# A change to a kernel

A Trainium2 kernel in Tile. Each change is traced through the code before it is run; then its result is given, and at the end why.

## The inputs

From the reference program:

~~~python
D_MODEL = 2048
BATCH = 1
SEQ = 256
DEPTH = 2
DEC_BATCH = 1
DEC_SEQ = 512
PAST_LEN = 128
N_BRANCH = 4
W_BR = D_MODEL // N_BRANCH
D_MIX = N_BRANCH * W_BR
H_GDN = 4
DK_GDN = W_BR // H_GDN
GDN_CONV = 5
GDN_CHUNK = 64
H_DIFF = 4
DV_DIFF = W_BR // H_DIFF
DQK_DIFF = DV_DIFF // 2
ROT_DIM = DQK_DIFF // 4
ROPE_THETA = 500000.0
Q_BLOCK = 128
CONV_W = 3
H_MEM = 4
D_MEM_HEAD = W_BR // H_MEM
N_MEM = 256
EPS = 1e-6
IN_SPLITS = (3 * W_BR, 2 * H_GDN, 2 * H_GDN, W_BR,
             W_BR, W_BR, W_BR, W_BR,
             W_BR, W_BR, W_BR, W_BR,
             W_BR, W_BR)
IN_COLS = sum(IN_SPLITS)
IN_SPLIT_IDX = tuple(int(i) for i in np.cumsum(IN_SPLITS)[:-1])
kernel_name = 'hybrid_gdn_diffattn_shortconv_memory_encoder'
_drawn_inputs = setup_inputs
def setup_inputs(seed: int = 0) -> dict:
    key = jax.random.key(seed)
    ks = jax.random.split(key, 20)
    nrm = jax.random.normal
    dt = jnp.exp(jax.random.uniform(ks[10], (DEPTH, 2, H_GDN), minval=math.log(1e-3), maxval=math.log(1e-1)))
    return {
        'x_prompt': nrm(ks[0], (BATCH, SEQ, D_MODEL), jnp.float32),
        'x_sample': nrm(ks[1], (DEC_BATCH, DEC_SEQ, D_MODEL), jnp.float32),
        'mem_prompt': nrm(ks[2], (BATCH, N_MEM, D_MODEL), jnp.float32),
        'mem_sample': nrm(ks[3], (DEC_BATCH, N_MEM, D_MODEL), jnp.float32),
        'norm_pre': 1.0 + 0.01 * nrm(ks[4], (DEPTH, D_MODEL), jnp.float32),
        'norm_post': 1.0 + 0.01 * nrm(ks[5], (DEPTH, D_MODEL), jnp.float32),
        'norm_mem': 1.0 + 0.01 * nrm(ks[6], (DEPTH, D_MODEL), jnp.float32),
        'w_in': nrm(ks[7], (DEPTH, D_MODEL, IN_COLS), jnp.float32) * D_MODEL ** -0.5,
        'gdn_conv': nrm(ks[8], (DEPTH, GDN_CONV, 3 * W_BR), jnp.float32) * GDN_CONV ** -0.5,
        'gdn_A_log': jnp.log(jax.random.uniform(ks[9], (DEPTH, 2, H_GDN), minval=1.0, maxval=16.0)),
        'gdn_dt_bias': jnp.log(jnp.expm1(dt)),
        'gdn_norm': 1.0 + 0.01 * nrm(ks[11], (DEPTH, DK_GDN), jnp.float32),
        'diff_lambda': 0.1 * nrm(ks[12], (DEPTH, 4, DQK_DIFF), jnp.float32),
        'diff_norm': 1.0 + 0.01 * nrm(ks[13], (DEPTH, DV_DIFF), jnp.float32),
        'conv_w': nrm(ks[14], (DEPTH, CONV_W, W_BR), jnp.float32) * CONV_W ** -0.5,
        'w_mem_kv': nrm(ks[15], (DEPTH, D_MODEL, 2 * W_BR), jnp.float32) * D_MODEL ** -0.5,
        'w_out': nrm(ks[16], (DEPTH, D_MIX, D_MODEL), jnp.float32) * D_MIX ** -0.5,
    }
def setup_inputs(seed=0):
    import zlib
    import numpy as np
    out = dict(_drawn_inputs(seed))
    spreads = {}
    factors = {'norm_pre': 2.798,
     'norm_post': 4.923,
     'norm_mem': 42.136,
     'gdn_norm': 189.685,
     'diff_norm': 200.0,
     'diff_lambda': 3.959}
    for name, (base, spread) in spreads.items():
        noise = np.random.default_rng([zlib.crc32(name.encode()), seed]).standard_normal(out[name].shape)
        drawn = base * np.exp(spread * noise) if base else spread * noise
        out[name] = __import__('jax').numpy.asarray(drawn.astype(out[name].dtype))
    for name, factor in factors.items():
        out[name] = (out[name] * factor).astype(out[name].dtype)
    return out
~~~

## The kernel

This version passes the check below. Parts that the changes do not touch are left out, as marked.

~~~python
import math
from contextlib import ExitStack
import numpy as np
import concourse.bass as bass
import concourse.tile as tile
from concourse import mybir
F32 = mybir.dt.float32
F32R = mybir.dt.float32r
I32 = mybir.dt.int32
AF = mybir.ActivationFunctionType
ALU = mybir.AluOpType
AX = mybir.AxisListType
PSUM = bass.MemoryType.PSUM
DRAM = bass.MemoryType.DRAM
P = 128
D = 2048
KT = D // P
NS, NP = 512, 256
T = NS + NP
NCH = T // P
DEPTH = 2
NMEM = 256
EPS = 1e-6
GROUPS = ((0, NS, 0, 4), (NS, NP, 4, 2))
COL = dict(aq=0, ak=512, av=1024, az=1552, bq=2064, bk=2576, bv=3088, bz=3600,
           cb=4112, cc=4624, cx=5136, cz=5648, mq=6160, mz=6672)
DECO, BETO = 1536, 1544
PARTS = dict(A=("ak", "aq", "av", "az"), B=("bq", "bk", "bv", "bz"), C=("cc", "cx", "cb", "cz"), M=("mq", "mz"))
def unit_order():
    u = [(p, h) for h in range(3) for g in "ABCM" for p in PARTS[g]]
    return u + [(p, 3) for p in PARTS["A"] + PARTS["B"] + ("cc", "cx", "mq", "mz", "cb", "cz")]
UNITS = unit_order()
UIDX = {u: i for i, u in enumerate(UNITS)}
NU = len(UNITS)
YORD = [0, 4, 8, 12, 1, 5, 9, 13, 2, 6, 10, 14, 3, 7, 15, 11]
NSLOT = 24
TICK = 0.6
class Job:
    def __init__(self, src, segs, out, done=None, ready=None, wscale=None, start=None):
        self.src, self.segs, self.out, self.done, self.ready = src, segs, out, done, ready
        self.wscale, self.start = wscale, start
        self.w = [None] * 4
class Task:
    def __init__(self, gen):
        self.gen, self.need, self.wait = gen, 0, 0
class Trunk:
    def __init__(self, ctx, tc, io):
        self.ctx, self.tc, self.nc, self.io = ctx, tc, tc.nc, io
        self.uid = 0
        self.cst = ctx.enter_context(tc.tile_pool(name="cst", bufs=1))
        self.hp = ctx.enter_context(tc.tile_pool(name="hp", bufs=KT))
        self.wp = ctx.enter_context(tc.tile_pool(name="wp", bufs=3))
        self.sm = ctx.enter_context(tc.tile_pool(name="sm", bufs=2))
        self.pp = ctx.enter_context(tc.tile_pool(name="pp", bufs=2, space=PSUM))
        self.ps = ctx.enter_context(tc.tile_pool(name="ps", bufs=4, space=PSUM))
        self.dr = ctx.enter_context(tc.tile_pool(name="dr", bufs=2, space=DRAM))
        self.tasks = []
        self.jobs = []
    def nm(self, s):
        self.uid += 1
        return f"{s}_{self.uid}"
    def small(self, m, tag, bufs=None):
        return self.sm.tile([P, m], F32, tag=tag, name=self.nm(tag), bufs=bufs)
    def psl(self):
        return self.ps.tile([P, 512], F32, tag="s", name=self.nm("s"))
    def ppt(self):
        return self.pp.tile([P, 1024], F32, tag="pp", name=self.nm("pp"))
    def sc(self, name="t"):
        return self.wk.tile([P, 774], F32, tag="t", name=self.nm(name), bufs=NSLOT)
    def sc3(self, name="t"):
        return self.sc(name)[:, :T].rearrange("p (n c) -> p n c", n=NCH)
    def hslot(self, g):
        return self.hp.tile([P, 2, GROUPS[g][1]], F32R, tag=f"h{g}", name=self.nm(f"h{g}"))
    def spawn(self, gen, front=False):
        t = Task(gen)
        if front:
            self.tasks.insert(0, t)
        else:
            self.tasks.append(t)
    def tick(self):
        room = 4
        for t in list(self.tasks):
            if t.wait > 0:
                t.wait -= 1
                continue
            if t.need > room:
                continue
            room -= t.need
            try:
                r = next(t.gen)
            except StopIteration:
                self.tasks.remove(t)
                continue
            t.need, t.wait = r if isinstance(r, tuple) else (r or 0, 0)
    def until(self, cond):
        n = 0
        while not cond():
            self.tick()
            n += 1
            assert n < 2000, "a task waits for something that never comes"
    def wload(self, i):
        if i < len(self.quarters):
            job, q = self.quarters[i]
            rf = self.wp.tile([P, 4, P], F32, tag="raw", name=self.nm("raw"))
            self.nc.sync.dma_start(rf, job.src[:, 4 * q:4 * q + 4, :])
            job.w[q] = rf
    def wsplit(self, i):
        if i >= len(self.quarters):
            return
        nc = self.nc
        job, q = self.quarters[i]
        rf = job.w[q]
        hi = self.wp.tile([P, 4, P], F32R, tag="hi", name=self.nm("hi"))
        lo = self.wp.tile([P, 4, P], F32R, tag="lo", name=self.nm("lo"))
        if job.wscale is None:
            nc.scalar.copy(hi, rf)
            nc.vector.tensor_tensor(lo, rf, hi.bitcast(F32), ALU.subtract)
        else:
            for j in range(4):
                w = job.wscale[:, 4 * q + j:4 * q + j + 1]
                nc.scalar.activation(hi[:, j, :], rf[:, j, :], AF.Copy, scale=w)
                nc.vector.scalar_tensor_tensor(lo[:, j, :], rf[:, j, :], w, hi[:, j, :].bitcast(F32),
                                               ALU.mult, ALU.subtract)
        job.w[q] = (hi, lo)
    def run_jobs(self):
        nc = self.nc
        self.quarters = [(job, q) for job in self.jobs for q in range(4)]
        for i in range(3):
            self.wload(i)
        for i in range(2):
            self.wsplit(i)
        work = 1.0
        for i, (job, q) in enumerate(self.quarters):
            if q == 0 and job.start is not None:
                job.start()
            if work >= TICK or q == 0:
                self.tick()
                work = 0.0
            work += sum(GROUPS[g][1] for g in job.segs) / T
            self.wload(i + 3)
            self.wsplit(i + 2)
            if job.ready is not None:
                self.until(lambda: job.ready(q))
            if q == 0:
                job.ps = job.out()
            hi, lo = job.w[q]
            for j in range(4):
                k = 4 * q + j
                for w, x in ((hi, 0), (hi, 1), (lo, 0)):
                    for g in job.segs:
                        o, n = GROUPS[g][:2]
                        nc.tensor.matmul(job.ps[:, o:o + n], w[:, j, :], job.H[g][k][:, x, :],
                                         start=(k == 0 and w is hi and x == 0), stop=(k == KT - 1 and w is lo))
            if q == 3 and job.done is not None:
                job.done(job.ps)
        self.until(lambda: not self.tasks)
    def job(self, src, segs, out, H, **kw):
        j = Job(src, segs, out, **kw)
        j.H = H
        self.jobs.append(j)
        return j
    def load_consts(self):
        nc, io, cst = self.nc, self.io, self.cst
        def ld(name, shape, src):
            t = cst.tile(shape, F32, name=name)
            nc.gpsimd.dma_start(t, src)
            return t
        self.nmem = cst.tile([P, DEPTH, KT], F32, name="nmem_s")
        nc.scalar.dma_start(self.nmem, io["nmem"])
        m = ld("masks_s", [P, 6, P], io["masks"])
        self.ident, self.LE, self.GT, self.GE, self.LT, self.ones = (m[:, i, :] for i in range(6))
        self.npre = ld("npre_s", [P, DEPTH, KT], io["npre"])
        self.npost = ld("npost_s", [P, DEPTH, KT], io["npost"])
        self.ropeC = ld("ropeC", [P, NS], io["rope_c"])
        self.ropeS = ld("ropeS", [P, NS], io["rope_s"])
        self.gconv = ld("gconv_s", [P, DEPTH, 12, 5], io["gconv"])
        self.cconv = ld("cconv_s", [P, DEPTH, 4, 3], io["cconv"])
        self.gn = ld("gnorm_s", [P, DEPTH], io["gnorm"])
        self.dn = ld("dnorm_s", [P, DEPTH], io["dnorm"])
        self.dtb = ld("dtb_s", [P, DEPTH, 8], io["dtb"].partition_broadcast(P))
        self.alog = ld("alog_s", [P, DEPTH, 8], io["alog"].partition_broadcast(P))
    def params(self):
        nc, cst = self.nc, self.cst
        lpt, prt = self.sc("lp"), self.sc("lpr")
        lp = lpt[:, 0:512].rearrange("p (l a c) -> p l a c", l=DEPTH, a=4)
        pr = prt[:, 0:256].rearrange("p (l a c) -> p l a c", l=DEPTH, a=2)
        nc.gpsimd.dma_start(lp, self.io["dlam"].partition_broadcast(P))
        self.gnw = cst.tile([P, DEPTH], F32, name="gnw")
        nc.vector.tensor_scalar(self.gnw, self.gn, 0.5, None, ALU.mult)
        self.dnw = cst.tile([P, DEPTH], F32, name="dnw")
        self.nA = cst.tile([P, DEPTH, 8], F32, name="nA")
        nc.scalar.activation(self.nA, self.alog, AF.Exp)
        nc.vector.tensor_scalar(self.nA, self.nA, -1.0, None, ALU.mult)
        self.nlam = cst.tile([P, DEPTH], F32, name="nlam")
        sm = cst.tile([P, DEPTH, 2], F32, name="lamsm")
        for l in range(DEPTH):
            li = 0.8 - 0.6 * math.exp(-0.3 * l)
            nc.vector.tensor_scalar(self.dnw[:, l:l + 1], self.dn[:, l:l + 1], 0.5 * (1.0 - li), None, ALU.mult)
            for j in range(2):
                nc.vector.tensor_tensor(pr[:, l, j, :], lp[:, l, 2 * j, :], lp[:, l, 2 * j + 1, :], ALU.mult)
        nc.vector.tensor_reduce(sm, pr, AX.X, ALU.add)
        nc.scalar.activation(sm, sm, AF.Exp)
        for l in range(DEPTH):
            li = 0.8 - 0.6 * math.exp(-0.3 * l)
            nc.vector.tensor_tensor(self.nlam[:, l:l + 1], sm[:, l, 1:2], sm[:, l, 0:1], ALU.subtract)
            nc.vector.tensor_scalar(self.nlam[:, l:l + 1], self.nlam[:, l:l + 1], -li, None, ALU.add)
    def rsqrt(self, s, m, tag="rs"):
        nc = self.nc
        y = self.small(m, tag + "y")
        t = self.small(m, tag + "t")
        nc.vector.tensor_scalar(y.bitcast(I32), s.bitcast(I32), 1, None, ALU.logical_shift_right)
        nc.vector.tensor_scalar(y.bitcast(I32), y.bitcast(I32), -1, 0x5F3759DF, ALU.mult, ALU.add)
        for _ in range(3):
            nc.vector.tensor_tensor(t, y, y, ALU.mult)
            nc.vector.scalar_tensor_tensor(t, t, -0.5, s, ALU.mult, ALU.mult)
            nc.vector.scalar_tensor_tensor(y, t, 1.5, y, ALU.add, ALU.mult)
        return y
    def rstd_rows(self, acc, off, width, out):
        nc = self.nc
        nch = width // P
        yield 1
        ps = self.psl()
        for n in range(nch):
            nc.tensor.matmul(ps[:, n:n + 1], acc[:, off + n * P:off + (n + 1) * P], self.ones[:, 0:1])
        s = self.small(nch, "nbs")
        nc.vector.tensor_scalar(s, ps[:, :nch], 1.0 / D, EPS, ALU.mult, ALU.add)
        y = self.rsqrt(s, nch, "nb")
        dgt = self.sc("dg")
        dg = dgt[:, :width].rearrange("p (n c) -> p n c", n=nch)
        nc.vector.tensor_tensor(dg, self.ident.unsqueeze(1).to_broadcast([P, nch, P]),
                                y.unsqueeze(2).to_broadcast([P, nch, P]), ALU.mult)
        yield 2
        for o in range(0, width, 512):
            w = min(512, width - o)
            pb = self.psl()
            nc.tensor.matmul(pb[:, :w], self.ones, dgt[:, o:o + w])
            nc.scalar.copy(out[:, off + o:off + o + w], pb[:, :w])
    def split(self, slot, t):
        nc = self.nc
        nc.scalar.copy(slot[:, 0, :], t)
        nc.vector.tensor_tensor(slot[:, 1, :], t, slot[:, 0, :].bitcast(F32), ALU.subtract)
    def memory_jobs(self):
        nc, io = self.nc, self.io
        W = 2 * NMEM
        self.kTd = [self.dr.tile([P, 4, W], F32, tag=f"kTd{l}", name=f"kTd{l}", bufs=1) for l in range(DEPTH)]
        self.vd = [self.dr.tile([P, 4, 512], F32, tag=f"vd{l}", name=f"vd{l}", bufs=1) for l in range(DEPTH)]
        H = [[], None]
        self.mem_rb, self.kv_done = None, 0
        def load():
            acc = self.sc("macc")
            mt = []
            for k in range(KT):
                t = self.sc("mem")[:, :W]
                nc.sync.dma_start(t, io["memT"][k * P:(k + 1) * P, :])
                mt.append(t)
            for q in range(4):
                for k in range(4 * q, 4 * q + 4):
                    s = self.hslot(0)
                    H[0].append(s)
                    if k % 2:
                        nc.vector.tensor_copy(s[:, 0, :], mt[k])
                        nc.gpsimd.tensor_tensor(s[:, 1, :], mt[k], s[:, 0, :].bitcast(F32), ALU.subtract)
                    else:
                        self.split(s, mt[k])
                yield 0
            for k in range(KT):
                if k == 0:
                    nc.scalar.activation(acc[:, :W], mt[k], AF.Square)
                elif k % 2:
                    sq = self.sc("msq")[:, :W]
                    nc.gpsimd.tensor_tensor(sq, mt[k], mt[k], ALU.mult)
                    nc.vector.tensor_tensor(acc[:, :W], acc[:, :W], sq, ALU.add)
                else:
                    sq = self.sc("msq")[:, :W]
                    nc.scalar.activation(sq, mt[k], AF.Square)
                    nc.gpsimd.tensor_tensor(acc[:, :W], acc[:, :W], sq, ALU.add)
                if k % 8 == 7:
                    yield 0
            rb = self.sc("mrb")
            yield from self.rstd_rows(acc, 0, W, rb)
            self.mem_rb = rb
            yield 0
            self.params()
        def evac(l, c):
            def done(ps):
                def go():
# ... lines 287 to 291 left out
                    if c < 4:
                        yield 0
                        nc.sync.dma_start(self.kTd[l][:, c, :], t[:, :W])
                        return
                    yield 1
# ... lines 297 to 301 left out
                    yield 0
                    nc.sync.dma_start(self.vd[l][:, :, (c - 4) * P:(c - 3) * P],
                                      t2[:, :W].rearrange("p (m c) -> p m c", m=4))
                self.spawn(go(), front=True)
            return done
        self.spawn(load())
        for l in range(DEPTH):
            for c in range(8):
                last = l == DEPTH - 1 and c == 7
                self.job(io["wkv"][l, c], (0,), self.ppt, H, done=evac(l, c), wscale=self.nmem[:, l, :],
                         ready=lambda q, i=8 * l + c: len(H[0]) >= 4 * q + 4 and self.kv_done >= i - 1,
                         start=(lambda: self.spawn(self.first_sample())) if last else
                               ((lambda: self.spawn(self.first_x())) if l == 0 and c == 2 else None))
    def first_x(self):
        nc, io = self.nc, self.io
        acc = self.sc("xacc")
        xs = self.xs = []
        self.x_rb = None
        for k in range(KT):
            t = self.sc("x")[:, :T]
            nc.sync.dma_start(t, io["xT"][k * P:(k + 1) * P, :])
            xs.append(t)
            if k % 2:
                yield 0
        for k in range(KT):
            if k == 0:
                nc.scalar.activation(acc[:, :T], xs[k], AF.Square)
            else:
                sq = self.sc("xsq")[:, :T]
                nc.scalar.activation(sq, xs[k], AF.Square)
                nc.gpsimd.tensor_tensor(acc[:, :T], acc[:, :T], sq, ALU.add)
            yield 0
        rb = self.sc("xrb")
        yield from self.rstd_rows(acc, 0, T, rb)
        yield 0
        for k in range(KT):
            nc.vector.scalar_tensor_tensor(xs[k], xs[k], self.npre[:, 0, k:k + 1], rb[:, :T], ALU.mult, ALU.mult)
            s = self.hslot(1)
            self.split(s, xs[k][:, NS:T])
            self.Hl[0][1].append(s)
            yield 0
        self.x_rb = rb
    def first_sample(self):
        for q in range(4):
            yield 0
            while self.x_rb is None:
                yield 0
            for k in range(4 * q, 4 * q + 4):
                s = self.hslot(0)
                self.split(s, self.xs[k][:, 0:NS])
                self.Hl[0][0].append(s)
    def decay_weights(self, l):
        nc = self.nc
        rawt = self.sc("dbraw")
        raw = rawt[:, 0:KT * 16].rearrange("p (k c) -> p k c", k=KT)
        nc.sync.dma_start(raw, self.io["wdb"][l])
        yield 0
        wt = self.wk.tile([P, 774], F32R, tag="t", name=self.nm("dbw"), bufs=NSLOT)
        w = self.dbw = wt[:, 0:KT * 32].rearrange("p (k c) -> p k c", k=KT)
        nc.scalar.copy(w[:, :, 0:16], raw)
        nc.vector.tensor_tensor(w[:, :, 16:32], raw, w[:, :, 0:16].bitcast(F32), ALU.subtract)
    def decay_products(self, l, g, H):
        nc, w = self.nc, self.dbw
        o, n = GROUPS[g][:2]
        ps = self.psl()
        for k in range(KT):
            for x in range(2):
                nc.tensor.matmul(ps[:32, :n], w[:, k, :], H[g][k][:, x, :],
                                 start=(k == 0 and x == 0), stop=(k == KT - 1 and x == 1))
        if self.dT is None:
            self.dT = self.sc("dT")
        nc.scalar.copy(self.dT[:32, o:o + n], ps[:32, :n])
# ... lines 374 to 393 left out
        be = self.small(8 * NCH, "be4", 2).rearrange("p (e n) -> p e n", e=8)
# ... lines 395 to 414 left out
    def gate(self, ps):
        nc = self.nc
        g = self.sc("gate")
        nc.scalar.activation(g[:, :T], ps[:, :T], AF.Tanh, scale=0.5)
        nc.vector.scalar_tensor_tensor(g[:, :T], g[:, :T], 1.0, ps[:, :T], ALU.add, ALU.mult)
        return g
    def head_norm_out(self, o, c, w, st, l, yi):
# ... lines 422 to 427 left out
        yield 0
        if c is not None:
            c2 = self.small(NCH, "c2")
            nc.vector.tensor_tensor(c2, c, c, ALU.mult)
            nc.vector.tensor_tensor(so, so, c2, ALU.mult)
        nc.vector.tensor_scalar(so, so, 1.0 / P, EPS, ALU.mult, ALU.add)
        r = self.rsqrt(so, NCH, "hn")
        if c is not None:
            nc.vector.tensor_tensor(r, r, c, ALU.mult)
        nc.gpsimd.tensor_tensor(o, o, r.unsqueeze(2).to_broadcast([P, NCH, P]), ALU.mult)
        while "g" not in st:
            yield 0
        g = st["g"]
# ... lines 441 to 443 left out
        for off, ln, n0, nn in GROUPS:
# ... lines 445 to 448 left out
        for (off, ln, n0, nn), pt in zip(GROUPS, pts):
            nc.vector.scalar_tensor_tensor(y[:, off:off + ln], pt[:, :ln], w, g[:, off:off + ln], ALU.mult, ALU.mult)
        yield from self.store_y(l, yi, y)
    def store_y(self, l, yi, y):
        yield 0
        self.nc.sync.dma_start(self.yd[yi], y[:, :T])
        self.ydone.add((l, yi))
    def gdn_conv(self, l, ti, ps, dst, st, flag):
# ... lines 457 to 461 left out
        nc.scalar.copy(cb[:, 516:772], ps[:, 512:768])
        acc = self.sc("cva")
        a = acc[:, 0:770]
        w = self.gconv[:, l, ti, :]
        nc.vector.tensor_scalar(a, cb[:, 0:770], w[:, 0:1], None, ALU.mult)
# ... lines 467 to 471 left out
        for (off, ln, n0, nn), s in zip(GROUPS, (0, 514)):
            nc.vector.scalar_tensor_tensor(
                dst[:, n0:n0 + nn, :], cb[:, s:s + ln].rearrange("p (n c) -> p n c", n=nn), 1.0,
                acc[:, s:s + ln].rearrange("p (n c) -> p n c", n=nn), ALU.add, ALU.mult)
        st[flag] = dst
    def A(self, l, h):
        st = {}
        def conv(flag, ti):
            return lambda ps: self.spawn(self.gdn_conv(l, ti, ps, self.sc3("a" + flag), st, flag), front=True)
        def gate(ps):
            def go():
                st["g"] = self.gate(ps)
                yield 0
            self.spawn(go(), front=True)
        return dict(ak=(lambda: self.spawn(self.gdn(l, h, st)), conv("k", 4 + h)), aq=(None, conv("q", h)),
                    av=(None, conv("v", 8 + h)), az=(None, gate))
    def gdn(self, l, h, st):
        nc = self.nc
        while l not in self.dec:
            yield 0
        dec = self.dec[l]
# ... lines 493 to 499 left out
        A = []
        for d in range(2):
# ... lines 502 to 511 left out
            A.append(a)
        while "k" not in st:
            yield 0
        k = st["k"]
# ... lines 516 to 519 left out
        for off, ln, n0, nn in GROUPS:
# ... lines 521 to 535 left out
        U = []
        for d in range(2):
            nc.vector.tensor_tensor(nD[:, d, :], dec["be"][:, 2 * h + d, :], rk2, ALU.mult)
# ... lines 539 to 543 left out
        yield 0
        while "q" not in st:
            yield 0
        q = st["q"]
# ... lines 548 to 563 left out
        for off, ln, n0, nn in GROUPS:
# ... lines 565 to 573 left out
        nc.vector.tensor_scalar(cq, rq, P ** -0.5, None, ALU.mult)
        while "v" not in st:
            yield 0
        v = st["v"]
        yield 2
        nv = self.sc3("nv")
        for off, ln, n0, nn in GROUPS:
# ... lines 581 to 583 left out
            nc.vector.tensor_tensor(nv[:, n0:n0 + nn, :], pt[:, :ln].rearrange("p (n c) -> p n c", n=nn),
                                    nE[:, n0:n0 + nn].unsqueeze(2).to_broadcast([P, nn, P]), ALU.mult)
        while "inv" not in st:
            yield 0
        o = self.sc3("ao")
        yield from self.gdn_scan(h, dec, k, q, ktok, nv, U, A, nD, nDR, o)
        yield from self.head_norm_out(o, cq, self.gnw[:, l:l + 1], st, l, h)
    def gdn_inverse(self, wt, st):
        nc, wk = self.nc, self.wk
# ... lines 593 to 600 left out
        ud = self.dr.tile([2, NCH, P, 32], F32, tag="ud", name=self.nm("ud"))
        nc.sync.dma_start(ud.rearrange("d n p c -> p d n c"), cd)
        yield 0
        ul = wk.tile([48, 32, 32], F32, tag="ul", name=self.nm("ul"), bufs=1)
        nc.sync.dma_start(ul, ud.rearrange("d n (b r) c -> (d n b) r c", b=4))
        tl = self.sc("tl")[:48]
        yield 0
# ... lines 608 to 619 left out
        xd = self.dr.tile([2, NCH, P, 32], F32, tag="xd", name=self.nm("xd"))
        nc.sync.dma_start(xd.rearrange("d n (b r) c -> (d n b) r c", b=4), ul)
        yield 0
        c2t = self.sc("c2")
        c2 = c2t[:, :2 * NCH * 32].rearrange("p (d n c) -> p d n c", d=2, n=NCH)
        nc.sync.dma_start(c2, xd.rearrange("d n p c -> p d n c"))
        yield 0
        ct = self.sc("ct")
# ... lines 628 to 644 left out
        for n in range(NCH):
            for d, R, C in pairs:
                rhs = c2[b32[R], 0, n, :] if d == 0 else ct[b32[R], n, :]
                nc.tensor.matmul(z3[b32[C], n, :], wt[d][b32[R], n, b32[C]], rhs)
        zt = self.sc("z")
# ... lines 650 to 669 left out
        for n in range(NCH):
            for d in range(2):
                R, C = h64[d], h64[1 - d]
# ... lines 673 to 679 left out
        for n in range(NCH):
            for d in range(2):
                R, C = h64[d], h64[1 - d]
                nc.tensor.matmul(w3[R, n, :], z[C, n, :], wt[d][C, n, C])
        for d in range(2):
            R, C = h64[d], h64[1 - d]
            nc.vector.tensor_copy(wt[d][R, :, C], w3[R])
        st["inv"] = True
    def gdn_scan(self, h, dec, k, q, ktok, nv, W, A, nD, nDR, o):
        nc, wk = self.nc, self.wk
        chains = [(0, [0, 1, 2, 3]), (1, [3, 2, 1, 0]), (0, [4, 5]), (1, [5, 4])]
        S = [None] * 4
        seen = set()
        def add_o(n, src, sc=None):
            if n not in seen:
                if sc is None:
                    nc.vector.tensor_copy(o[:, n, :], src)
                else:
                    nc.vector.tensor_scalar(o[:, n, :], src, sc, None, ALU.mult)
                seen.add(n)
            elif sc is None:
                nc.vector.tensor_tensor(o[:, n, :], o[:, n, :], src, ALU.add)
            else:
                nc.vector.scalar_tensor_tensor(o[:, n, :], src, sc, o[:, n, :], ALU.mult, ALU.add)
        def quad(name):
            return self.sc(name)[:, 0:512].rearrange("p (a c) -> p a c", a=4)
        for step in range(4):
            act = [(ci, d, ch[step], step == len(ch) - 1) for ci, (d, ch) in enumerate(chains) if step < len(ch)]
            r = {}
            if step == 0:
                for ci, d, n, _ in act:
                    r[ci] = nv[:, n, :]
            else:
                yield 2
                rt = quad("r")
# ... lines 715 to 730 left out
            for ci, d, n, _ in act:
                nc.tensor.matmul(pb[:, ci * P:(ci + 1) * P], W[d][:, n, :], r[ci])
            for ci, d, n, last in act:
                nc.scalar.activation(xt[:, ci, :], pb[:, ci * P:(ci + 1) * P], AF.Copy, scale=nD[:, d, n:n + 1])
                if not last:
                    nc.vector.tensor_scalar(xrt[:, ci, :], pb[:, ci * P:(ci + 1) * P], nDR[:, d, n:n + 1], None, ALU.mult)
            yield 2
            pc = {}
            for i in range(0, len(act), 2):
                pt = self.psl()
                for j, (ci, d, n, last) in enumerate(act[i:i + 2]):
                    pc[ci] = pt[:, j * 256:(j + 1) * 256]
                    if not last:
                        nc.tensor.matmul(pc[ci][:, P:2 * P], ktok[:, n, :], xrt[:, ci, :])
                    nc.tensor.matmul(pc[ci][:, 0:P], A[d][:, n, :], xt[:, ci, :])
            for ci, d, n, last in act:
                if last:
                    continue
                src = pc[ci][:, P:2 * P]
                if step == 0:
                    S[ci] = wk.tile([P, P], F32, tag=f"S{ci}", name=self.nm("S"), bufs=1)
                    nc.vector.tensor_copy(S[ci], src)
                else:
                    nc.vector.scalar_tensor_tensor(S[ci], S[ci], dec["eT"][:, 2 * h + d, n:n + 1], src,
                                                   ALU.mult, ALU.add)
# ... lines 756 to 762 left out
        for off, ln, _, _ in GROUPS:
            nc.gpsimd.tensor_tensor(t[:, off:off + ln], t[:, off:off + ln], self.ropeC[:, :ln], ALU.mult)
        yield 0
        for off, ln, _, _ in GROUPS:
# ... lines 767 to 772 left out
        st = {}
        def qk(flag, scale):
            def done(ps):
                def go():
                    t = self.sc("b" + flag)
                    nc.scalar.activation(t[:, :T], ps[:, :T], AF.Copy, scale=scale)
                    yield 0
                    yield from self.rope(t[:, :T])
                    st[flag] = t
                self.spawn(go(), front=True)
            return done
        def vdone(ps):
            def go():
                vT = self.sc("vT")
                nc.scalar.copy(vT[:, :T], ps[:, :T])
                yield 2
                v = self.sc3("bv")
                for off, ln, n0, nn in GROUPS:
                    pt = self.psl()
                    for n in range(nn):
                        nc.tensor.transpose(pt[:, n * P:(n + 1) * P], vT[:, (n0 + n) * P:(n0 + n + 1) * P], self.ident)
                    nc.scalar.copy(v[:, n0:n0 + nn, :].rearrange("p n c -> p (n c)"), pt[:, :ln])
                st["v"] = v
            self.spawn(go(), front=True)
        def gate(ps):
            def go():
                st["g"] = self.gate(ps)
                yield 0
            self.spawn(go(), front=True)
        return dict(bq=(lambda: self.spawn(self.diff(l, h, st)), qk("q", 0.125)), bk=(None, qk("k", 1.0)),
                    bv=(None, vdone), bz=(None, gate))
    def diff(self, l, h, st):
        while "k" not in st or "q" not in st:
            yield 0
        o = self.sc3("bo")
        st["n"] = 0
        t = Task(self.diff_group(l, GROUPS[0], st, o))
        self.tasks.append(t)
        yield from self.diff_group(l, GROUPS[1], st, o)
        while st["n"] < 2:
            yield 0
        yield from self.head_norm_out(o, None, self.dnw[:, l:l + 1], st, l, 4 + h)
    def diff_group(self, l, group, st, o):
        nc = self.nc
        q, k = st["q"], st["k"]
        off, ln, n0, nn = group
        for qb in range(nn):
# ... lines 820 to 823 left out
            E = [self.sc("E")[:, :ln] for _ in range(2)]
# ... lines 825 to 840 left out
            PT = self.sc("PT")
            nc.scalar.copy(PT[:, :ln], pt[:, :ln])
            while "v" not in st:
                yield 0
            yield 1
# ... lines 846 to 852 left out
    def M(self, l, h):
        nc = self.nc
        st = {}
        def start():
            kv = [self.sc("mk")[:, :2 * NMEM], self.sc("mv")[:, :512].rearrange("p (m c) -> p m c", m=4)]
            nc.sync.dma_start(kv[0], self.kTd[l][:, h, :])
            nc.sync.dma_start(kv[1], self.vd[l][:, :, h * P:(h + 1) * P])
            st["kv"] = kv
        def qdone(ps):
            def go():
                q = self.sc("mq")
                nc.scalar.copy(q[:, :T], ps[:, :T])
                st["q"] = q
                yield 0
            self.spawn(go(), front=True)
            self.spawn(self.mem(l, h, st))
        def gate(ps):
            def go():
                st["g"] = self.gate(ps)
                yield 0
            self.spawn(go(), front=True)
        return dict(mq=(start, qdone), mz=(None, gate))
    def mem(self, l, h, st):
        nc = self.nc
        scale = P ** -0.5
        while "q" not in st:
            yield 0
        q, (kT, v) = st["q"], st["kv"]
        y = None
        for p in range(3):
            g = 0 if p < 2 else 1
            yield 1
            pt = self.psl()
# ... lines 886 to 907 left out
            PT = self.sc("mPT")
            nc.scalar.copy(PT[:, :512], pq)
            while "g" not in st:
                yield 0
            yield 1
# ... lines 913 to 920 left out
    def C(self, l, i):
        nc = self.nc
        st = {}
        def cc(ps):
            def go():
                st["c"] = self.sc("cc")
                nc.scalar.copy(st["c"][:, :T], ps[:, :T])
                yield 0
            self.spawn(go(), front=True)
        def cx(ps):
            def go():
# ... lines 932 to 936 left out
                yield 0
                acc = st["a"] = self.sc("ca")
                a = acc[:, 0:769]
                w = self.cconv[:, l, i, :]
                nc.vector.tensor_scalar(a, cb[:, 0:769], w[:, 0:1], None, ALU.mult)
                for t in (1, 2):
                    nc.vector.scalar_tensor_tensor(a, cb[:, t:t + 769], w[:, t:t + 1], a, ALU.mult, ALU.add)
            self.spawn(go(), front=True)
        def cbd(ps):
            def go():
                y, acc = self.sc("cy"), st.pop("a")
                nc.vector.scalar_tensor_tensor(y[:, 0:NS], ps[:, 0:NS], 0.5, acc[:, 0:NS], ALU.mult, ALU.mult)
                nc.vector.scalar_tensor_tensor(y[:, NS:T], ps[:, NS:T], 0.5, acc[:, 513:769], ALU.mult, ALU.mult)
                st["y"] = y
                yield 0
            self.spawn(go(), front=True)
        def cz(ps):
            def go():
                g = self.gate(ps)
                y = st.pop("y")
                nc.vector.tensor_tensor(y[:, :T], y[:, :T], g[:, :T], ALU.mult)
                yield from self.store_y(l, 8 + i, y)
            self.spawn(go(), front=True)
        return dict(cc=(None, cc), cx=(None, cx), cb=(None, cbd), cz=(None, cz))
    def layer_jobs(self, l, first):
        io = self.io
        heads = {}
        H = self.Hl[l]
        self.Y[l] = [[], []]
        def part(name, h):
            g = name[0].upper()
            if (g, h) not in heads:
                heads[g, h] = getattr(self, g)(l, h)
            return heads[g, h][name]
        pss = {}
        def grab(i):
            def get():
                if i not in pss:
                    pss[i] = self.ppt()
                return pss[i]
            return get
        for gi, g in enumerate(first):
            for i in range(2):
                n, h = UNITS[i]
                s, d = part(n, h)
                def start(s=s, gi=gi, g=g, i=i):
                    if gi == 0 and i == 0:
                        self.yd = [self.dr.tile([P, T], F32, tag=f"y{k}", name=self.nm("y"), bufs=1) for k in range(KT)]
                        if s is not None:
                            s()
                    if i == 0:
                        if gi == 0:
                            self.spawn(self.decay_weights(l))
                            self.tick()
                            self.tick()
                        self.until(lambda: len(H[g]) == KT)
                        self.decay_products(l, g, H)
                        if gi == 1:
                            self.spawn(self.decays(l), front=True)
                self.job(io["wu"][l, i], (g,), grab(i), H, start=start, done=d if gi == 1 else None,
                         ready=lambda q, g=g: len(H[g]) >= 4 * q + 4)
        for i in range(2, NU):
            n, h = UNITS[i]
            s, d = part(n, h)
            if i == NU - 1:
                assert s is None
                s = lambda: self.spawn(self.y_split(l, 0))
            self.job(io["wu"][l, i], (0, 1), self.ppt, H, start=s, done=d)
        self.out_jobs(l)
    def y_split(self, l, g):
        nc = self.nc
        off, ln = GROUPS[g][:2]
        yield 0
        for i, yi in enumerate(YORD):
            while (l, yi) not in self.ydone:
                yield 0
            t = self.sc("yl")
            nc.sync.dma_start(t[:, :ln], self.yd[yi][:, off:off + ln])
            s = self.hslot(g)
            self.split(s, t[:, :ln])
            self.Y[l][g].append(s)
            if i % 4 == 3:
                yield 0
    def out_jobs(self, l):
        nc, io = self.nc, self.io
        Y = self.Y[l]
        st = dict(ys=[None] * KT, acc=None)
        def evac(m, g):
            off, ln = GROUPS[g][:2]
            def done(ps):
                def go():
                    if st["ys"][m] is None:
                        st["ys"][m] = self.sc("ys")
                    if st["acc"] is None:
                        st["acc"] = self.sc("acc")
                    y, acc = st["ys"][m][:, off:off + ln], st["acc"][:, off:off + ln]
                    nc.vector.tensor_copy(y, ps[:, off:off + ln])
                    if m == 0:
                        nc.scalar.activation(acc, ps[:, off:off + ln], AF.Square)
                    else:
                        sq = self.sc("osq")[:, :ln]
                        nc.scalar.activation(sq, ps[:, off:off + ln], AF.Square)
                        nc.gpsimd.tensor_tensor(acc, acc, sq, ALU.add)
                    if m == KT - 1:
                        self.spawn(self.finish(l, g, st))
                    yield 0
                self.spawn(go(), front=True)
            return done
        for g in range(2):
            for m in range(KT):
                start = None
                if g == 0 and m == 1:
                    start = lambda: self.spawn(self.y_split(l, 1))
                self.job(io["wo"][l, m], (g,), self.ppt, Y, start=start, done=evac(m, g),
                         ready=lambda q, g=g: len(Y[g]) >= 4 * q + 4)
    def finish(self, l, g, st):
        nc, io = self.nc, self.io
        last = l == DEPTH - 1
        off, ln = GROUPS[g][:2]
        ys = [y[:, off:off + ln] for y in st["ys"]]
        xin = io["xT"] if l == 0 else self.xd
        xout = io["yT"] if last else self.xd
        rb = self.sc("orb")
        xs = {}
        def load(m):
            if m < KT:
                xs[m] = self.sc("xl")[:, :ln]
                nc.sync.dma_start(xs[m], xin[m * P:(m + 1) * P, off:off + ln])
        load(0)
        load(1)
        yield from self.rstd_rows(st["acc"], off, ln, rb)
        yield 0
        acc = None if last else self.sc("acc2")
        for m in range(KT):
            load(m + 2)
            nc.vector.scalar_tensor_tensor(ys[m], ys[m], self.npost[:, l, m:m + 1], rb[:, off:off + ln],
                                           ALU.mult, ALU.mult)
            (nc.vector if m % 2 else nc.gpsimd).tensor_tensor(ys[m], ys[m], xs.pop(m), ALU.add)
            nc.sync.dma_start(xout[m * P:(m + 1) * P, off:off + ln], ys[m])
            if not last:
                a = acc[:, off:off + ln]
                if m == 0:
                    nc.scalar.activation(a, ys[m], AF.Square)
                else:
                    sq = self.sc("fsq")[:, :ln]
                    nc.scalar.activation(sq, ys[m], AF.Square)
                    nc.gpsimd.tensor_tensor(a, a, sq, ALU.add)
            if m % 2:
                yield 0
        if last:
            return
        rb = self.sc("orb2")
        yield from self.rstd_rows(acc, off, ln, rb)
        yield 0
        for m in range(KT):
            nc.vector.scalar_tensor_tensor(ys[m], ys[m], self.npre[:, l + 1, m:m + 1], rb[:, off:off + ln],
                                           ALU.mult, ALU.mult)
            s = self.hslot(g)
            self.split(s, ys[m])
            self.Hl[l + 1][g].append(s)
            if m % 2:
                yield 0
    def run(self):
        tc, nc = self.tc, self.nc
        self.dec, self.Y, self.ydone, self.dT = {}, {}, set(), None
        self.xd = self.dr.tile([D, T], F32, tag="xd2", name="xd2", bufs=1)
        self.Hl = [[[], []] for _ in range(DEPTH)]
        with tc.tile_pool(name="wk", bufs=1) as wk:
            self.wk = wk
            with tc.manual_schedule():
                self.load_consts()
                self.memory_jobs()
                for l in range(DEPTH):
                    self.layer_jobs(l, (1, 0) if l == 0 else (0, 1))
                self.run_jobs()
def body(tc, io):
    with ExitStack() as ctx:
        Trunk(ctx, tc, io).run()
def host_arrays(x_prompt, x_sample, mem_prompt, mem_sample, norm_pre, norm_post, norm_mem, w_in, gdn_conv,
                gdn_A_log, gdn_dt_bias, gdn_norm, diff_lambda, diff_norm, conv_w, w_mem_kv, w_out):
    def f(a):
        return np.asarray(a)
    def c(a):
        return np.ascontiguousarray(a)
    def cols(w, o, n):
        return w[:, o:o + n].reshape(KT, P, n).transpose(1, 0, 2)
    w_in, w_kv, w_o = f(w_in), f(w_mem_kv), f(w_out)
    a = {}
    a["xT"] = c(np.concatenate([f(x_sample)[0].T, f(x_prompt)[0].T], axis=1))
    a["memT"] = c(np.concatenate([f(mem_sample)[0].T, f(mem_prompt)[0].T], axis=1))
    a["wu"] = np.stack([np.stack([cols(w_in[l], COL[n] + P * h, P) for n, h in UNITS]) for l in range(DEPTH)])
    db = [DECO + 4 * d + h for h in range(4) for d in range(2)] + [BETO + 4 * d + h for h in range(4) for d in range(2)]
    a["wdb"] = c(w_in[:, :, db].reshape(DEPTH, KT, P, 16).transpose(0, 2, 1, 3))
    a["wkv"] = np.stack([np.stack([cols(w_kv[l], P * i, P) for i in range(8)]) for l in range(DEPTH)])
    rows = np.concatenate([np.arange(P) + P * k for k in YORD])
    a["wo"] = np.stack([np.stack([cols(w_o[l][rows], P * i, P) for i in range(KT)]) for l in range(DEPTH)])
    for n, v in (("npre", norm_pre), ("npost", norm_post), ("nmem", norm_mem)):
        a[n] = c(f(v).reshape(DEPTH, KT, P).transpose(2, 0, 1))
    a["gconv"] = c(f(gdn_conv).reshape(DEPTH, 5, 12, P).transpose(3, 0, 2, 1))
    a["cconv"] = c(f(conv_w).reshape(DEPTH, 3, 4, P).transpose(3, 0, 2, 1))
    a["gnorm"] = c(f(gdn_norm).T)
    a["dnorm"] = c(f(diff_norm).T)
    a["dtb"] = c(f(gdn_dt_bias).transpose(0, 2, 1).reshape(DEPTH, 8))
    a["alog"] = c(f(gdn_A_log).transpose(0, 2, 1).reshape(DEPTH, 8))
    a["dlam"] = c(f(diff_lambda))
    i = np.arange(P)
    t, s = i[:, None], i[None, :]
    a["masks"] = c(np.stack([t == s, t <= s, t > s, t >= s, t < s, t >= 0 * s], axis=1).astype(np.float32))
    inv = (500000.0 ** (-np.arange(0, 16, 2, dtype=np.float64) / 16)).astype(np.float32)
    ang = (np.arange(NS, dtype=np.float32)[None, :] * inv[:, None]).astype(np.float64)
    rc, rs = np.ones((P, NS), np.float32), np.zeros((P, NS), np.float32)
    for j in (0, 64):
        rc[j:j + 8] = rc[j + 8:j + 16] = np.cos(ang)
        rs[j:j + 8] = -np.sin(ang)
        rs[j + 8:j + 16] = np.sin(ang)
    a["rope_c"], a["rope_s"] = rc, rs
    return a
def build(arrays):
    import concourse.bacc as bacc
    nc = bacc.Bacc("TRN2", target_bir_lowering=False, num_devices=1)
    io = {n: nc.dram_tensor(n, a.shape, mybir.dt.from_np(a.dtype), kind="ExternalInput").ap() for n, a in arrays.items()}
    io["yT"] = nc.dram_tensor("yT", (D, T), F32, kind="ExternalOutput").ap()
    with tile.TileContext(nc) as tc:
        body(tc, io)
    return nc
def kernel(**inputs):
    from concourse import bass_utils
    arrays = host_arrays(**inputs)
    nc = build(arrays)
    res = bass_utils.run_bass_kernel_spmd(nc, [arrays], core_ids=[0])
    yT = np.asarray(res.results[0]["yT"])
    y_sample = np.ascontiguousarray(yT[:, :NS].T)[None]
    y_prompt = np.ascontiguousarray(yT[:, NS:].T)[None]
    return y_prompt, y_sample
~~~

## The check

Each version is built for the chip and then run in the instruction-level simulator with its race detector on. The run must end, and the outputs must be finite and agree with the reference within bounds. A version can fail by a data race, a semaphore race, a deadlock, NaN or inf, wrong values, a read of memory that it has not written, or a refusal by the build. The simulator fills memory that was never written with NaN and refuses most reads of bytes that still belong to an earlier tile. Tile gives a tile its slot at its first write; tiles of one tag take their slots in the order in which the code first writes them, while other ready work may be reordered; a deadlock over slots is found when the kernel is built. The race detector takes semaphore waits and drains, with what follows from them, as order. Queue order serves between TensorE's matmuls and transposes, except in the row-tile case below; on another engine it does not order a compute instruction's write after an earlier compute instruction's read, whatever the distance. It also counts as data races, when nothing orders them, two engines on one PSUM bank and 32-partition quadrant, reads included; two matmuls from different row tiles of one tiling mode into one bank and quadrant; and two Pool instructions in which different Q7 cores both read or both write the same 16 partitions, the cores being counted from each operand's start partition. A wait on an engine's compute instruction covers its earlier compute instructions. Most reads of SBUF or PSUM bytes last written under another tensor's name are refused, padding included.

## Change 1, to the kernel above

~~~diff
--- before.py
+++ after.py
@@ -33,7 +33,8 @@
 UIDX = {u: i for i, u in enumerate(UNITS)}
 NU = len(UNITS)
 YORD = [0, 4, 8, 12, 1, 5, 9, 13, 2, 6, 10, 14, 3, 7, 15, 11]
-NSLOT = 24
+NSLOT = 23
+NW = 4
 TICK = 0.6
 class Job:
     def __init__(self, src, segs, out, done=None, ready=None, wscale=None, start=None):
@@ -49,7 +50,7 @@
         self.uid = 0
         self.cst = ctx.enter_context(tc.tile_pool(name="cst", bufs=1))
         self.hp = ctx.enter_context(tc.tile_pool(name="hp", bufs=KT))
-        self.wp = ctx.enter_context(tc.tile_pool(name="wp", bufs=3))
+        self.wp = ctx.enter_context(tc.tile_pool(name="wp", bufs=NW))
         self.sm = ctx.enter_context(tc.tile_pool(name="sm", bufs=2))
         self.pp = ctx.enter_context(tc.tile_pool(name="pp", bufs=2, space=PSUM))
         self.ps = ctx.enter_context(tc.tile_pool(name="ps", bufs=4, space=PSUM))
@@ -125,9 +126,9 @@
     def run_jobs(self):
         nc = self.nc
         self.quarters = [(job, q) for job in self.jobs for q in range(4)]
-        for i in range(3):
+        for i in range(NW):
             self.wload(i)
-        for i in range(2):
+        for i in range(NW - 1):
             self.wsplit(i)
         work = 1.0
         for i, (job, q) in enumerate(self.quarters):
@@ -137,8 +138,8 @@
                 self.tick()
                 work = 0.0
             work += sum(GROUPS[g][1] for g in job.segs) / T
-            self.wload(i + 3)
-            self.wsplit(i + 2)
+            self.wload(i + NW)
+            self.wsplit(i + NW - 1)
             if job.ready is not None:
                 self.until(lambda: job.ready(q))
             if q == 0:
@@ -1056,7 +1057,9 @@
         ys = [y[:, off:off + ln] for y in st["ys"]]
         xin = io["xT"] if l == 0 else self.xd
         xout = io["yT"] if last else self.xd
-        rb = self.sc("orb")
+        if "rb" not in st:
+            st["rb"] = self.sc("orb")
+        rb = st["rb"]
         xs = {}
         def load(m):
             if m < KT:
@@ -1066,13 +1069,14 @@
         load(1)
         yield from self.rstd_rows(st["acc"], off, ln, rb)
         yield 0
-        acc = None if last else self.sc("acc2")
+        acc = st["acc"]
         for m in range(KT):
             load(m + 2)
             nc.vector.scalar_tensor_tensor(ys[m], ys[m], self.npost[:, l, m:m + 1], rb[:, off:off + ln],
                                            ALU.mult, ALU.mult)
             (nc.vector if m % 2 else nc.gpsimd).tensor_tensor(ys[m], ys[m], xs.pop(m), ALU.add)
-            nc.sync.dma_start(xout[m * P:(m + 1) * P, off:off + ln], ys[m])
+            if m:
+                nc.sync.dma_start(xout[(m - 1) * P:m * P, off:off + ln], ys[m - 1])
             if not last:
                 a = acc[:, off:off + ln]
                 if m == 0:
@@ -1083,9 +1087,9 @@
                     nc.gpsimd.tensor_tensor(a, a, sq, ALU.add)
             if m % 2:
                 yield 0
+        nc.sync.dma_start(xout[D - P:D, off:off + ln], ys[KT - 1])
         if last:
             return
-        rb = self.sc("orb2")
         yield from self.rstd_rows(acc, off, ln, rb)
         yield 0
         for m in range(KT):
~~~

### Trace

1. The hunks in order:
 - `NSLOT` 24 to 23 (tag "t" of `wk`), and a new `NW = 4`.
 - Pool `wp` goes from 3 to `NW` bufs (tags "raw", "hi", "lo").
 - `run_jobs` primes 4 loads and 3 splits. In the loop, loads run at `i + NW` and splits at `i + NW - 1`.
 - `finish` takes one "orb" tile per layer, kept in `st["rb"]`.
 - `acc2` goes; `st["acc"]` is reused.
 - The store of `ys[m]` moves one trip later, with a last store after the loop.
 - `orb2` goes; the second `rstd_rows` writes `rb` again.

2. Weight ring. Before the loop, loads 0..3 fill four "raw" tiles and splits 0..2 fill three "hi"/"lo" pairs. Trip 0 calls `wload(4)`, which needs the slot of raw 0; its reader `wsplit(0)` is already written. It then calls `wsplit(3)`, the fourth and still free pair. Trip 1: `wload(5)` needs raw 1, split before the loop; `wsplit(4)` needs pair 0, read last by trip 0's matmuls. Trip 100: `wload(104)` reuses raw 100, split at trip 97; `wsplit(103)` reuses pair 99, read at trip 99. At the end, `if i < len(self.quarters)` and `if i >= len(self.quarters)` stop both. Does any slot wait point forward in the code? No: each release is written earlier. `hi, lo = job.w[q]` at trip i was set at trip i-3 or earlier, or in priming.

3. Does the earlier split read unwritten data? `wsplit(0..2)` reads `self.nmem` through `job.wscale`; `load_consts` writes it first in the code, and Tile makes the semaphore. Closed.

4. Space. A "raw", "hi" or "lo" tile is 4*128*4 = 2048 bytes, so three more of them add 6144. A slot less saves 774*4 = 3096, or 3104 padded to 32. Growth is about 3040 bytes.
 Printed total: `cst` about 8512 with padding; `hp` 16*(4096+2048) = 98304; `wp` 12*2048 = 24576; tag "t" 23*3104 = 71392; `ul` 4096 and four `S` tiles 2048. Sum 208928. About 208 KiB is what the Trainium skill's SBUF page leaves usable, so about 3,900 bytes remain for `sm` and any tile in left-out lines. The printed `sm` tags are small: `be4` takes 2*192, those with `NCH` columns 2*32 each. The tags of `decays` and `gdn` are left out, so the total cannot be formed. This stays open as a risk.

5. Store delay. Trip 0 stores nothing; trip 1 stores `ys[0]` to rows 0..127 by `xout[(m - 1) * P:m * P, ...]`; trip 8 stores `ys[7]` to rows 896..1023; trip 15 stores `ys[14]` to rows 1792..1919. After the loop `xout[D - P:D, ...]` takes rows 1920..2047 from `ys[15]`. All 16 blocks go out once. In the last layer this store comes before `return`, and `self.until(lambda: not self.tasks)` drives the generator there. In layer 0 the later `npre` multiply overwrites `ys[m]`; that write follows the store in the code, and Tile tracks the dependency. Layer 1's reads of `self.xd` come far later.

6. Shared `rb`. `finish(l, 0)` writes and reads columns 0..511, `finish(l, 1)` columns 512..767, since `rstd_rows` writes `out[:, off + o:off + o + w]`. The second `rstd_rows` overwrites the same columns after the `npost` loop has read them; the write after read crosses from VectorE to ScalarE and is tracked by Tile. No column is read before its own group's write. Both calls use the tile under one name.

7. Reused `acc`. Group 0's sum in columns 0..511 is read by the matmuls of the first `rstd_rows`, traced whole before the `m` loop. At m = 0, `nc.scalar.activation(a, ys[m], AF.Square)` overwrites rather than adds, so no old sum stays. Meanwhile the group 1 jobs write columns 512..767: `acc = ... st["acc"][:, off:off + ln]`. Disjoint. For group 1, `finish` is spawned after m = 15's add. In the last layer `acc` has no further use. Values hold.

8. Does 23 slots deadlock in `finish`? Take layer 0, group 0, beside the group 1 output jobs: 16 `ys`, `acc`, `rb`, at most three `xl` = 21, and a passing `osq` makes 22. Can it run into `finish(0, 1)`? Group 1 quarters add 256/768 = 0.333 each, so a job ticks at q = 0 and q = 2: 32 ticks. `finish(0, 0)` takes three ticks to the loop, eight in it, three for the second norm, eight and an end: about 23. It ends first.

9. Now `finish(0, 1)`. Layer 1's first start spawns `decay_weights` and ticks twice; `dbraw` is dead by the second tick, where `dbw` is written and `finish` begins. `decay_products(1, 0, H)` writes `dT`. Both stay live, because the second product waits on `len(H[1]) == KT`. Base: 16 + `acc` + `rb` + `dbw` + `dT` = 20. At `load(m + 2)` the tiles m, m+1 and m+2 are live: 23. `fsq` comes after the add that ends `xl` m, so 20 + 2 + 1 = 23 again. In the first norm, `dg` and two `xl` also make 23. The task `gdn` holds at `while l not in self.dec` before any tile, and the unit jobs with gi = 0 have `done=None`. So the peak fits exactly, with every freed slot's last reader earlier in the code.

10. The opening: 16 `mem`, `macc` and one `msq` make 18. Job 2 spawns `first_x` when the squares have passed (four ticks for the splits, two for the squares, before job 2). Then 16 `xs`, `xacc`, `mrb`, `dg`, `xrb` = 20 plus an evacuation tile or two: 22. It fits. Parts of the evacuation are left out.

11. The heads' body (`gdn`, `diff_group`, `mem`) has left-out allocations, so its peak against 23 cannot be counted. The printed lines show no shortage there. All new operands keep their dtype, shape and engine; PSUM use is unchanged.

12. Weighing: the weight ring, stores, `rb` and `acc` close on order and indices. The two open points are the slot peak in the heads and some 3,900 bytes left for small tiles. The riskiest new access is the `xl` load in `finish(0, 1)`, which takes the 23rd slot; it is closed by `xs.pop(m)` in the add before `fsq`, and by the removal of `acc2` and `orb2`. The forecast is a pass, with a slot deadlock as the first alternative and a space refusal as the second.

Verdict before the run: it passes the check (chance of passing: 72 in 100).

### Result

The version passed the check.

## Why change 1 passed

A near version deadlocked:

~~~text
DeadlockException: Deadlock detected!
Tile fsq_2639_15701 (needed by I-15702, InstActivation from kernel.py::1084) is waiting for a slot of tag 't' of pool 'wk' (bufs=22); all of that tag's slots are held by acc2_2636_15690, dT_2622_15628, dbw_2617_15587, orb_2618_15590, xl_2637_15691, xl_2638_15696, ys_2056_12842, ys_2095_12979, ys_2118_13077, ys_2133_13155, ys_2148_13233, ys_2163_13311, ys_2178_13389, ys_2193_13467, ys_2208_13545, ys_2223_13623, ys_2238_13701, ys_2253_13779, ys_2268_13857, ys_2283_13935, ys_2298_14013, ys_2313_14091.
If the tiles on a line above must be live at the same time, raise bufs= for their tag or give some of them another tag.
[cut]
~~~

From that version to this one:

~~~diff
--- before.py
+++ after.py
@@ -34,5 +34,5 @@
 NU = len(UNITS)
 YORD = [0, 4, 8, 12, 1, 5, 9, 13, 2, 6, 10, 14, 3, 7, 15, 11]
-NSLOT = 22
+NSLOT = 23
 NW = 4
 TICK = 0.6
@@ -1058,5 +1058,7 @@
         xin = io["xT"] if l == 0 else self.xd
         xout = io["yT"] if last else self.xd
-        rb = self.sc("orb")
+        if "rb" not in st:
+            st["rb"] = self.sc("orb")
+        rb = st["rb"]
         xs = {}
         def load(m):
@@ -1068,5 +1070,5 @@
         yield from self.rstd_rows(st["acc"], off, ln, rb)
         yield 0
-        acc = None if last else self.sc("acc2")
+        acc = st["acc"]
         for m in range(KT):
             load(m + 2)
@@ -1089,5 +1091,4 @@
         if last:
             return
-        rb = self.sc("orb2")
         yield from self.rstd_rows(acc, off, ln, rb)
         yield 0
~~~

The tightest printed place is `finish` for group 1 of layer 0, beside the start of layer 1. Sixteen `ys`, the sum, `orb`, `dbw` and `dT` hold 20 slots, and two prefetched `xl` make 22.

The near version, with 22 slots, stopped there: its message lists `acc2_2636`, `dT_2622`, `dbw_2617`, `orb_2618`, two `xl` and sixteen `ys`, and `fsq_2639` waits. `NSLOT = 23` gives that `fsq` its slot. The kernel before the change had 24.

Replacing `acc2` with `acc = st["acc"]` does not lower this count. In the near version the old sum's last read was in the first norm, so `acc2` had simply taken its place. Keeping the removals while leaving 22 slots was not run, but the count is still 23.

Why later work did not free an `xl` is likely queue order. The add of the next even `m` is on GpSimd, behind the add that reads `fsq`. VectorE work traced after the `yield` can wait for ScalarE copies, and ScalarE is held by the `fsq` activation.

The deciding rule, live tiles against slots of one tag, comes from the code and the message. The build pass also shows that the small tiles fit.

On a chip. No chip run of this version is shown, and a pass in the simulator leaves that open.

The trace in hindsight. The forecast was right. Step 9 decided it: 20 + 2 + 1 = 23 matches the near message's 22 holders plus `fsq`, names included, with `acc2` where the step has `acc`.

Step 12 is false where it says the `xl` load is closed "by the removal of `acc2` and `orb2`". With `acc2` the base is also 16 + 4 = 20, because the old sum has been released, and `orb2` is not yet written. The 23 slots close it.

The other printed numbers recount correctly, 208928 bytes among them. The pass settles both open doubts: the unseen small tiles fit, and the heads' peak, which step 11 left to unprinted lines, does not deadlock at 23. Step 10 rested partly on the left-out evacuation.

To carry over. When a change lowers the slot count of a shared tag, list the live tiles where one task's tail overlaps the next layer's start. Count a replaced tile as a saving only if the old one would still be live there.
